# A change to a kernel

A Trainium2 kernel in Tile for eight cores. Each change is traced through the code before it is run; then its result is given, and at the end why.

## The inputs

From the reference program:

~~~python
D_MODEL = 1024
BATCH = 1
SEQ = 128
DEPTH = 2
DEC_BATCH = 1
DEC_SEQ = 512
PAST_LEN = 128
GRID_W = 64
MIX_WIDTH = D_MODEL
A_WIDTH = MIX_WIDTH // 2
A_HEADS = 4
A_DV = A_WIDTH // A_HEADS
A_DK = A_DV
QK = A_HEADS * A_DK
CONV_K = 3
DELTA_CHUNK = 64
B_WIDTH = MIX_WIDTH // 4
B_GROUPS = 4
B_GC = B_WIDTH // B_GROUPS
SGU_CHUNK = 128
C_WIDTH = MIX_WIDTH - A_WIDTH - B_WIDTH
POOL_WINDOWS = (2, 4, 8, 16)
C_GC = C_WIDTH // len(POOL_WINDOWS)
IN_SPLITS = (QK, QK, A_WIDTH, A_WIDTH, 2 * A_HEADS, 2 * A_HEADS, B_WIDTH, B_WIDTH, C_WIDTH)
IN_COLS = sum(IN_SPLITS)
FF_HIDDEN = ((8 * D_MODEL // 3 + 255) // 256) * 256
N_MOD = 6
EPS = 1e-6
kernel_name = 'hybrid_delta_sgu_pool_dit_step'
_first_inputs = setup_float32
_narrow_inputs = setup_float32
~~~

The reference program's inputs, by name, type and shape, before any split over the cores:

~~~text
x_prompt: bfloat16 [1, 128, 1024]
x_sample: bfloat16 [1, 512, 1024]
state_delta: bfloat16 [1, 2, 2, 4, 128, 128]
c: bfloat16 [1, 1024]
c_ctx: bfloat16 [1024]
w_in: bfloat16 [2, 1024, 2832]
conv_w: bfloat16 [2, 3, 1536]
a_log: bfloat16 [2, 2, 4]
dt_bias: bfloat16 [2, 2, 4]
delta_norm_g: bfloat16 [2, 128]
sgu_norm_g: bfloat16 [2, 256]
w_spatial: bfloat16 [2, 4, 128, 128]
b_spatial: bfloat16 [2, 4, 128]
w_pool: bfloat16 [2, 4, 64, 64]
pool_scale: bfloat16 [2, 256]
w_out: bfloat16 [2, 1024, 1024]
norm1_g: bfloat16 [2, 1024]
norm2_g: bfloat16 [2, 1024]
w_mod: bfloat16 [2, 1024, 6144]
b_mod: bfloat16 [2, 6144]
w_gu: bfloat16 [2, 1024, 5632]
w_down: bfloat16 [2, 2816, 1024]
norm_f: bfloat16 [1024]
~~~

## The kernel

This version passes the check below. Parts that the changes do not touch are left out, as marked.

~~~python
import numpy as np
import ml_dtypes
from concourse import mybir, bass
BF = mybir.dt.bfloat16
F32 = mybir.dt.float32
AF = mybir.ActivationFunctionType
ALU = mybir.AluOpType
AX = mybir.AxisListType
GRP = [list(range(8))]
# ... lines 10 to 15 stand in the diff
    hd = ("core_a", "core_b")
    return {
        "x_prompt": (None, a8, None),
        "x_sample": (None, a8, None),
        "state_delta": (None, None, "hbm", hd, None, None),
        "w_down": (None, a8, None),
        "w_spatial": (None, hd, None, None),
        "b_spatial": (None, hd, None),
        "w_pool": (None, hd, None, "hbm"),
        "norm1_g": (None, a8),
        "norm2_g": (None, a8),
        "pool_scale": (None, a8),
        "sgu_norm_g": (None, a8),
        "a_log": (None, "hbm", hd),
        "dt_bias": (None, "hbm", hd),
    }
def _consts():
    i = np.arange(128)
    tri0 = (i[:, None] <= i[None]).astype(np.float64)
    cols = [tri0, (1 - tri0) * NEG]
    cols.append(-1.0 * ((i[:, None] // 2 == i[None] // 2) & (i[:, None] % 2 == 0) & (i[None] % 2 == 1)))
    for l in range(1, 7):
        b = 1 << l
        sel = [c for c in range(128) if (c // b) % 2 == 0]
        cols.append(-1.0 * ((i[:, None] // (2 * b) == i[None, sel] // (2 * b)) & ((i[:, None] // b) % 2 == 1)))
    cdir = np.concatenate(cols, axis=1).astype(ml_dtypes.bfloat16)
    ident = np.eye(128).astype(ml_dtypes.bfloat16)
    pool = np.zeros((4, 128, 256))
    for g, win in enumerate((2, 4, 8, 16)):
        for which, seg in enumerate((64, 128)):
            for t in range(128):
                s0 = (t // seg) * seg
                p = t - s0
                lo = min(max(p - win // 2, 0), seg)
                hi = min(max(p + win - win // 2, 0), seg)
                pool[g, s0 + lo:s0 + hi, which * 128 + t] += 1.0 / (hi - lo)
# ... lines 52 to 59 left out
def kernel(tc, ins, outs):
    nc = tc.nc
    V, A, G, T, SP = nc.vector, nc.scalar, nc.gpsimd, nc.tensor, nc.sync
# ... lines 63 to 75 left out
    with ExitStack() as es:
        P = es.enter_context(tc.sbuf_pool(name="persist", bufs=1))
        W2 = es.enter_context(tc.sbuf_pool(name="work", bufs=2))
        W1 = es.enter_context(tc.sbuf_pool(name="work1", bufs=1))
# ... lines 80 to 82 left out
        def big(nm):
            return PB.tile([128, 1024], F32, name=nm, tag="big")
        def sm(nm):
            return PS.tile([128, 512], F32, name=nm, tag="sm")
        def pt(shape, dt, nm, tag=None):
            return P.tile(shape, dt, name=nm, tag=tag or nm)
# ... lines 89 to 96 left out
        I = Iw[:]
# ... lines 98 to 103 left out
        poolm = pt([128, 256], BF, "poolm")
        per = pt([128, 4], F32, "per")
        pec = pt([128, 256], F32, "pec")
        dm = pt([128, 2], F32, "dm")
# ... lines 108 to 117 left out
        def act(*a, **kw):
            return chained(lambda: A.activation(*a, **kw))
# ... lines 120 to 127 left out
        def expset():
            chained(lambda: A.preload_act_table_set("natural_log_exp_and_others"))
        def siluset():
            chained(lambda: A.preload_act_table_set("silu_and_others"))
        SP.dma_start(out=stA[0:8, :], in_=ins["c"][0].rearrange("(a b) -> a b", b=128))
        SP.dma_start(out=stA[8:16, :], in_=ins["c_ctx"][:].rearrange("(a b) -> a b", b=128))
        A.dma_start(out=Iw[:], in_=id_d[:, :])
        A.dma_start(out=xl[0:64, :], in_=ins["x_sample"][0])
        A.dma_start(out=xl[64:80, :], in_=ins["x_prompt"][0])
        A.dma_start(out=pec[:], in_=col_d[:, :])
# ... lines 138 to 146 left out
        G.dma_start(out=stA[28:30, :], in_=ins["norm1_g"][:, :])
        G.dma_start(out=stA[30:32, :], in_=ins["norm2_g"][:, :])
# ... lines 149 to 155 left out
        SP.dma_start(out=dm[:], in_=dir_d[ds(hf, 1), :, :].rearrange("a p n -> (a p) n"))
        JJ = pt([128, 2, 128], BF, "JJ")
        G.dma_start(out=cd[:], in_=cdir_d[:, :])
        G.dma_start(out=adt[:, 0:2], in_=ins["a_log"][:, :, :].flatten().partition_broadcast(128))
        G.dma_start(out=adt[:, 2:4], in_=ins["dt_bias"][:, :, :].flatten().partition_broadcast(128))
        G.dma_start(out=stB[0:8, :], in_=ins["norm_f"][:].rearrange("(a b) -> a b", b=128))
        G.dma_start(out=stB[26:28, :], in_=ins["delta_norm_g"][:, :])
        G.dma_start(out=stB[28:30, 32:64], in_=ins["pool_scale"][:, :])
        G.dma_start(out=stB[28:30, 96:128], in_=ins["pool_scale"][:, :])
        G.dma_start(out=stB[30:32, :], in_=ins["b_spatial"][:, 0, :])
# ... lines 166 to 168 left out
        V.memset(epc[:], EPS)
        epo = pt([128, 1], F32, "epo")
        V.memset(epo[:], EPS * EPS * 128)
# ... lines 172 to 187 left out
        SP.dma_start(out=poolm[:], in_=pool_d[ds(hh, 1), :, :].rearrange("a p n -> (a p) n"))
        def xchg(o, i, **kw):
            xchgs([(o, i)], **kw)
        def xchgs(pairs, **kw):
            with tc.collective(replica_groups=GRP, shared_outs=[o for o, _ in pairs], sems=1) as cc:
# ... lines 193 to 196 left out
                cc.wait_inc(recv, inc, acquire=[o for o, _ in pairs])
        def xchgs_each(items):
            with tc.collective(replica_groups=GRP, shared_outs=[o for o, _, _ in items], sems=len(items)) as cc:
                incs = [cc.remote_dma_broadcast_einops(o, i, remote_sem=cc.sems[n], **kw) for n, (o, i, kw) in enumerate(items)]
                for n, (o, _, _) in enumerate(items):
                    cc.wait_inc(cc.sems[n], incs[n], acquire=[o])
        def pair(nm):
            return big(nm)
        def blk(ps, f):
            o = (f // 4) * 512 + (f % 4) * 80
            return ps[:, o:o + 80]
# ... lines 208 to 227 left out
        pm = sm("pm0")
# ... lines 229 to 267 left out
        def send(nm, hh_):
            XA = [(pt([128, 4, 512], BF, f"XS{i}{nm}", f"XS{i}"), pt([128, 4, 128], BF, f"XP{i}{nm}", f"XP{i}")) for i in range(2)]
            aps = [[t[:] for t in x] for x in XA]
            with tc.collective(replica_groups=GRP, shared_outs=aps[0] + aps[1], sems=2) as cc:
                incs = []
                for i in range(2):
                    incs.append(sum(cc.remote_dma_broadcast_einops(r8k(XA[i][j]), hh_[i][j][:], remote_sem=cc.sems[i], repeat="R p k f -> S p k R f") for j in range(2)))
# ... lines 275 to 278 left out
        def warm(dep):
            pwm = sm("pwm")
# ... lines 281 to 284 left out
        zer = pt([128, 512], BF, "zer")
# ... lines 286 to 303 left out
        def r8(ap):
            return ap.rearrange("p (r n) -> p r n", r=8)
        def proj(ps, w, c0, c1, XA_, ks=range(8)):
# ... lines 307 to 313 left out
        ep = pt([128, 8, 3, 80], BF, "ep")
        ysd = pt([128, 5, 128], BF, "ysd")
        V.memset(ysd[:], 0.0)
        stp = pt([128, 2, 128], BF, "stp")
# ... lines 318 to 332 left out
        pv = pt([128, 32], F32, "pv")
        V.tensor_copy(pv[:], pst2[:, 0:32])
        ea = pt([128, 2], F32, "ea")
# ... lines 336 to 375 left out
        G.dma_start(out=sng[:], in_=ins["sgu_norm_g"][:, :].flatten().partition_broadcast(128))
        G.dma_start(out=wsp[:], in_=ins["w_spatial"][:, 0].rearrange("l t s -> t l s"))
        G.dma_start(out=wpl[:], in_=ins["w_pool"][:, 0].rearrange("l c d -> c l d"))
        G.dma_start(out=s0[:], in_=ins["state_delta"][0, :, 0, 0].rearrange("l k e -> k l e"))
        def load_wo(l):
# ... lines 381 to 385 left out
            for d_ in range(2):
                for i_, r0 in enumerate((512, 768)):
                    o_ = d_ * 64 + i_ * 32
                    SP.dma_start(out=b_[o_:o_ + 32], in_=wov[r0:r0 + 256, :].rearrange("(h d p) n -> d p h n", d=2, p=32)[d_])
            SP.dma_start(out=a_[:], in_=wov[0:512, :].rearrange("(r p) n -> p r n", p=128))
            return a_, b_
        def load_ff(l):
            gv = ins["w_gu"][l].rearrange("(k p) n -> p k n", p=128)
            g_ = pt([128, 8, 704], BF, f"wg{l}", "wg")
            d_ = pt([128, 3, 1024], BF, f"wd{l}", "wd")
            after(g_[:, 0, 0:1])
            after(g_[:, 0, 352:353])
            after(d_[:, 0, 0:1])
            after(d_[0:96, 2, 0:1])
            SP.dma_start(out=g_[:, :, 0:352], in_=gv[:, :, ds(pid * 352, 352)])
            SP.dma_start(out=g_[:, :, 352:704], in_=gv[:, :, ds(2816 + pid * 352, 352)])
            SP.dma_start(out=d_[:, 0:2, :], in_=ins["w_down"][l][0:256, :].rearrange("(k p) n -> p k n", p=128))
            SP.dma_start(out=d_[0:96, 2, :], in_=ins["w_down"][l][256:352, :])
            return g_, d_
        def late_consts():
            diags(1)
            sgh = pt([128, 64], F32, "sgh")
            V.tensor_scalar(sgh[:], sng[:], 0.5, None, ALU.mult)
            bsh = pt([128, 2], F32, "bsh")
            V.tensor_scalar(bsh[:], pv[:, 30:32], 0.5, None, ALU.mult)
            pws = sm("pws")
            for l in range(2):
                T.matmul(pws[:, l * 128:(l + 1) * 128], lhsT=wsp[:, l, :], rhs=I, start=True, stop=True)
            wsT = pt([128, 2, 128], BF, "wsT")
            V.tensor_copy(wsT[:], pws[:, 0:256].rearrange("p (l n) -> p l n", l=2))
            wp2 = pt([64, 2, 128], BF, "wp2")
            V.memset(wp2[:], 0.0)
            for d_ in range(2):
                V.tensor_scalar(wp2[:, :, d_ * 64 + 32:d_ * 64 + 64], wpl[:], dm[0:64, d_:d_ + 1], None, ALU.mult)
            return sgh, bsh, wsT, wp2
# ... lines 421 to 426 left out
        GR = ((0, 3), (3, 5))
        a2a = dict(rearrange="R p S f -> S p R f")
        gather = dict(repeat="R p f -> S p R f")
        def mods(l, pm, o):
            modmm(pm, o * 2, slabs[l * 4 + o])
        def mods_out(l, pm):
            n, b0 = (4, 0) if l == 0 else (6, 4)
            m = pt([128, n, 2], F32, f"ml{l}")
            V.tensor_tensor(m[:], pm[:, 0:2 * n].rearrange("p (a s) -> p a s", s=2), mb_[:, b0:b0 + n].unsqueeze(2).to_broadcast([128, n, 2]), ALU.add)
            V.tensor_tensor(m[:], m[:], mg_[:, b0:b0 + n].unsqueeze(2).to_broadcast([128, n, 2]), ALU.mult)
            ML_ = pt([128, 8, 2 * n], F32, f"ML{l}")
            return ML_[:], m[:].rearrange("p a b -> p (a b)"), gather
# ... lines 439 to 441 left out
        def mixer_body(l, w, gw, XA_):
            def u5(ap):
                return ap.rearrange("p (u n) -> p u n", n=128)
            qts = {}
            def sel_a(c, ps, parts=(0, 1)):
                if c not in qts:
                    qts[c] = W2.tile([128, 640], BF, name="qt", tag="qt")
                for i in parts:
                    o, n = ((0, 512), (512, 128))[i]
                    A.activation(qts[c][:, o:o + n], ps[:, o:o + n], AF.Identity, scale=dm[:, 0:1])
            def sel_v(c, ps, parts=(0, 1)):
                for i in parts:
                    if i == 0:
                        V.scalar_tensor_tensor(qf[c][:, 1:513], ps[:, 511::-1], dm[:, 1:2], qts[c][:, 0:512], ALU.mult, ALU.add)
                    else:
                        V.scalar_tensor_tensor(qf[c][:, 515:643], ps[:, 639:511:-1], dm[:, 1:2], qts[c][:, 512:640], ALU.mult, ALU.add)
            def conv_feat(c, pc, tps=range(3)):
                for tp_ in tps:
                    D = dg[:, l * 9 + c * 3 + tp_, :]
                    T.matmul(pc[:, 0:512], lhsT=D, rhs=qf[c][:, tp_:tp_ + 512], start=(tp_ == 0), stop=(tp_ == 2))
                    T.matmul(pc[:, 512:640], lhsT=D, rhs=qf[c][:, 514 + tp_:514 + tp_ + 128], start=(tp_ == 0), stop=(tp_ == 2))
# ... lines 463 to 467 left out
            def pj(ps, c, k0, k1):
                proj(ps, w, c * 128, c * 128 + 128, XA_, range(k0, k1))
# ... lines 470 to 473 left out
            def tok(t, k0, k1):
                if k0 == 0:
                    ptm_[t] = sm("ptm")
                for k in range(k0, k1):
                    T.matmul(ptm_[t][:, 0:160], lhsT=lhx(t, k), rhs=w[:, k, 528:688], start=(k == 0), stop=(k == 7))
            def tok_out(t, eng):
                if eng is A:
                    A.copy(tm[:, t, :], ptm_[t][:, 0:160])
                else:
                    V.tensor_copy(tm[:, t, :], ptm_[t][:, 0:160])
            psk = big("psk")
            pj(psk, 1, 0, 8)
            sel_a(1, psk, (0,))
            sel_v(1, psk, (0,))
            sel_a(1, psk, (1,))
            pgt = sm("pgt")
# ... lines 490 to 493 left out
            V.tensor_tensor(gt[:], pgt[:, 0:10].rearrange("p (t g) -> p g t", g=2), dtb[:, l, :].unsqueeze(2).to_broadcast([128, 2, 5]), ALU.add)
            ab = W2.tile([128, 2, 5], F32, name="ab", tag="ab")
            V.scalar_tensor_tensor(ab[:], gt[:], -1.0, gt[:], ALU.mult, ALU.max)
            sel_v(1, psk, (1,))
            act(ab[:], ab[:], AF.Exp, scale=-1.0)
            act(ab[:], ab[:], AF.Ln, bias=1.0)
            siluset()
            psq = big("psq")
            pj(psq, 0, 0, 5)
            V.scalar_tensor_tensor(ab[:], gt[:], 0.0, ab[:], ALU.max, ALU.add)
            V.tensor_tensor(ab[:], ab[:], cfc[:, l, :].unsqueeze(2).to_broadcast([128, 2, 5]), ALU.mult)
# ... lines 505 to 507 left out
            pc = big("pcf")
            conv_feat(1, pc)
            kc = pt([128, 640], BF, "kc")
            act(kc[:], pc[:, 0:640], AF.Silu)
            expset()
            pj(psq, 0, 5, 8)
            hlv = hl_[:].rearrange("p h c t -> p (h c) t")
            pgf = sm("pgf")
# ... lines 516 to 525 left out
            V.tensor_tensor(lb[:, 0], lb[:, 0], lb[:, 1], ALU.add)
            pgc = sm("pgc")
# ... lines 528 to 533 left out
            ex = W2.tile([128, 3, 5], F32, name="ex", tag="ex")
            V.tensor_tensor(ex[:, 1, :], gcs[:, 1], gcs[:, 0], ALU.subtract)
            pE = big("pE")
            for u0, nu in ((0, 4), (4, 1)):
                T.matmul(u5(pE[:, u0 * 128:(u0 + nu) * 128]), lhsT=I, rhs=mneg.unsqueeze(1).to_broadcast([128, nu, 128]), start=True, stop=False)
                for u in range(u0, u0 + nu):
                    for hl in range(2):
                        T.matmul(pE[:, u * 128:(u + 1) * 128], lhsT=ghl[:, hl, u:u + 1].to_broadcast([128, 128]), rhs=tri, start=False,
                                 stop=(hl == 1 and u == u0 + nu - 1))
            sqk = W1.tile([128, 640], BF, name="sqk", tag="sqk")
            V.tensor_tensor(sqk[:], kc[:], kc[:], ALU.mult)
            qraw = W1.tile([128, 640], BF, name="qraw", tag="qraw")
            V.tensor_copy(qraw[:], psq[:, 0:640])
            pn = sm("pn")
            for t in range(5):
                T.matmul(pn[:, t:t + 1], lhsT=sqk[:, t * 128:(t + 1) * 128], rhs=ones[:, 0:1], start=True, stop=True)
            pG = sm("pG")
            for u in range(4):
                for hl in range(2):
                    T.matmul(pG[:, u * 128:(u + 1) * 128], lhsT=ghl[:, hl, u:u + 1].to_broadcast([128, 128]), rhs=tri, start=(hl == 0), stop=(hl == 1))
            pkk = big("pkk")
            for t in range(5):
                ks = kc[:, t * 128:(t + 1) * 128]
                T.matmul(pkk[:, t * 128:(t + 1) * 128], lhsT=ks, rhs=ks, start=True, stop=True)
            lnn = W2.tile([128, 5], F32, name="lnn", tag="lnn")
            lcj = W2.tile([128, 2, 5], F32, name="lcj", tag="lcj")
            act(lnn[:], pn[:, 0:5], AF.Ln, bias=epc[:, 0:1])
            eg = pt([128, 512], BF, "eg")
            act(eg[:], pG[:], AF.Exp)
            tok(0, 0, 8)
            V.tensor_tensor(lcj[:, 0], lb[:, 0, :], lnn[:], ALU.subtract)
            V.tensor_tensor(lcj[:, 1], lcj[:, 0], gcs[:, 0], ALU.subtract)
            V.tensor_tensor(ex[:, 1, :], ex[:, 1, :], lcj[:, 0], ALU.add)
            tok_out(0, V)
            tok(1, 0, 8)
            dec = pt([128, 5, 128], BF, "dec")
            for t in range(5):
                act(dec[:, t, :], pE[:, t * 128:(t + 1) * 128], AF.Exp, bias=lcj[:, 1, t:t + 1])
            act(ex[:, 0, :], gcs[:, 0], AF.Exp)
            act(ex[:, 1, :], ex[:, 1, :], AF.Exp)
            act(ex[:, 2, :], gcs[:, 1], AF.Exp)
            rn0 = W2.tile([128, 5], F32, name="rn0", tag="rn0")
            act(rn0[:], lnn[:], AF.Exp, scale=0.5)
            siluset()
            X = pt([128, 5, 128], BF, "X")
            U = pt([128, 5, 128], BF, "U")
            TT = pt([128, 5, 128], BF, "TT")
# ... lines 581 to 604 stand in the diff
            G.tensor_tensor(kd[:], ktm[:], ex[:, 1, :].unsqueeze(2).to_broadcast([128, 5, 128]), ALU.mult)
            for o, n, f0, f1 in ((1, 512, 511, None), (515, 128, 639, 511)):
                q0 = W1.tile([128, n], BF, name=f"q0{n}", tag=f"q0{n}")
                G.tensor_scalar(q0[:], qraw[:, o - 1 if n == 512 else 512:640 if n == 128 else 512], dm[:, 0:1], None, ALU.mult)
                q1 = W1.tile([128, n], BF, name=f"q1{n}", tag=f"q1{n}")
                G.tensor_scalar(q1[:], qraw[:, f0:f1:-1], dm[:, 1:2], None, ALU.mult)
                G.tensor_tensor(qf[0][:, o:o + n], q0[:], q1[:], ALU.add)
            res = {}
            g1 = W1.tile([128, 5, 96], F32, name="g1", tag="g1")
            th = W1.tile([128, 5, 96], F32, name="th", tag="th")
            gl = pt([128, 5, 96], F32, "gl")
            gx = tm[:, :, 0:96]
            vn = W1.tile([128, 5, 32], BF, name="vn", tag="vn")
            vtm0 = pt([128, 5, 128], BF, "vtm0")
            vtm = pt([128, 5, 128], BF, "vtm")
            Am = pt([128, 3, 128], BF, "Am")
            def v_conv(t):
                if t == 0:
                    res["pcv"] = big("pcv")
                conv_tok(2, res["pcv"], t)
            def v_silu():
                act(vtm0[:], u5(res["pcv"][:, 0:640]), AF.Silu)
                G.tensor_tensor(vtm[:], vtm0[:], rn0[:].unsqueeze(2).to_broadcast([128, 5, 128]), ALU.mult)
            def gelu_sq():
                A.activation(g1[:], gx, AF.Square, scale=0.044715 ** 0.5)
            def gelu_arg():
                V.scalar_tensor_tensor(g1[:], g1[:], 1.0, gx, ALU.add, ALU.mult)
            def gelu_tanh():
# ... lines 633 to 638 stand in the diff
            def sgu_norm():
                rv = W2.tile([128, 5], F32, name="rv", tag="rv")
                V.tensor_reduce(rv[:], res["s2"][:], axis=AX.X, op=ALU.add)
                V.tensor_scalar(rv[:], rv[:], 1.0 / 64, 4 * EPS, ALU.mult, ALU.add)
# ... lines 643 to 670 stand in the diff
            def hcs(tl, b, sel, u0, u1):
                return tl[:, u0:u1].rearrange("p u (g two b) -> p u g two b", two=2, b=b)[:, :, :, sel, :]
            def hc1(tl, u, b, sel):
                return tl[:, u, :].rearrange("p (g two b) -> p g two b", two=2, b=b)[:, :, sel, :]
            for lv in range(1, 7):
# ... lines 676 to 707 stand in the diff
            pw = sm("pw")
            for t in range(4):
# ... lines 710 to 755 stand in the diff
                if i < 3:
# ... lines 757 to 834 stand in the diff
            for t in range(5):
# ... lines 836 to 841 stand in the diff
            if l == 0:
                items.append(mitem)
            else:
# ... lines 845 to 850 stand in the diff
            if l == 1:
                for l_ in range(2):
                    for d_ in range(2):
                        SP.dma_start(out=outs[2][0, l_, d_].rearrange("h k e -> k h e"),
                                     in_=sta[:].rearrange("p (h d) f -> p h d f", d=2)[:, :, d_, l_ * 128:(l_ + 1) * 128])
            eav = EA[:].rearrange("p (h d) n -> p h d n", d=2)
            oav = OA[:].rearrange("p (h d) n -> p h d n", d=2)
            po = sm("po")
            os_ = W1.tile([128, 4, 80], BF, name="os", tag="os")
            V.tensor_tensor(os_[:], oav[:, :, 0, :], oav[:, :, 1, :], ALU.add)
            so = W1.tile([128, 4, 80], BF, name="so", tag="so")
            A.activation(so[:], os_[:], AF.Square)
            T.matmul(po[:, 0:320], lhsT=ones[:], rhs=so[:].rearrange("p h n -> p (h n)"), start=True, stop=False, skip_group_check=True)
            T.matmul(po[:, 0:320].rearrange("p (h n) -> p h n", h=4), lhsT=ones[:], rhs=eav[:, :, 0, 160:240], start=False, stop=True, skip_group_check=True)
            eb = W1.tile([128, 4, 80], BF, name="eb", tag="eb")
            V.tensor_tensor(eb[:], eav[:, :, 0, 80:160], eav[:, :, 1, 80:160], ALU.add)
            ro = W1.tile([128, 4, 80], F32, name="ro", tag="ro")
            act(ro[:], po[:, 0:320].rearrange("p (h n) -> p h n", h=4), AF.Ln, bias=epo[:, 0:1], scale=1.0 / 128)
            act(ro[:], ro[:], AF.Exp, scale=-0.5)
            og = W1.tile([128, 4, 80], F32, name="og", tag="og")
            V.tensor_tensor(og[:], os_[:], eav[:, :, 0, 0:80], ALU.mult)
            yh = W1.tile([128, 4, 80], BF, name="yh", tag="yh")
            V.tensor_tensor(yh[:], og[:], ro[:], ALU.mult)
            pmx = pair("pmx")
            for f in range(8):
                for h_ in range(4):
                    T.matmul(blk(pmx, f), lhsT=wo[1][:, h_, f * 128:(f + 1) * 128], rhs=eb[:, h_, :], start=(f % 4 == 0 and h_ == 0), stop=True, skip_group_check=True)
            for f in range(8):
                for h_ in range(4):
                    acc(blk(pmx, f), wo[0][:, h_, f * 128:(f + 1) * 128], yh[:, h_, :])
            add_x(gcol, [half(pmx, 0), half(pmx, 1)])
        def ffn(XA_, wgd_, gc):
            g_, d_ = wgd_
            acts = []
            for j, (c0, n) in enumerate(((0, 128), (128, 128), (256, 96))):
                pg = big("pg")
                pu = big("pu")
# ... lines 888 to 895 left out
                act(sg[0:n, :], pg[0:n, 0:640], AF.Silu)
                ac = pt([128, 640], BF, f"ac{j}")
                V.tensor_tensor(ac[0:n, :], pu[0:n, 0:640], sg[0:n, :], ALU.mult)
                acts.append((ac, n))
            expset()
            drs = []
            for h_ in range(2):
                dp = pt([128, 8, 320], BF, f"dp{h_}")
                for q_ in range(4):
                    f = h_ * 4 + q_
                    pdn = big("pdn")
                    for k, (ac, n) in enumerate(acts):
                        T.matmul(pdn[:, 0:512], lhsT=d_[0:n, k, f * 128:(f + 1) * 128], rhs=ac[0:n, 0:512], start=(k == 0), stop=(k == 2))
                        T.matmul(pdn[:, 512:640], lhsT=d_[0:n, k, f * 128:(f + 1) * 128], rhs=ac[0:n, 512:640], start=(k == 0), stop=(k == 2))
                    o0 = q_ * 80
                    if q_ % 2 == 0:
                        A.activation(dp[:, :, o0:o0 + 64], r8(pdn[:, 0:512]), AF.Identity, scale=gc[:, f, 0:1])
                        V.tensor_scalar(dp[:, :, o0 + 64:o0 + 80], r8(pdn[:, 512:640]), gc[:, f, 1:2], None, ALU.mult)
                    else:
                        V.tensor_scalar(dp[:, :, o0:o0 + 64], r8(pdn[:, 0:512]), gc[:, f, 0:1], None, ALU.mult)
                        A.activation(dp[:, :, o0 + 64:o0 + 80], r8(pdn[:, 512:640]), AF.Identity, scale=gc[:, f, 1:2])
                dr = pt([128, 8, 320], BF, f"dr{h_}", f"XS{h_}")
                xchg(dr[:], dp[:], rearrange="R p S f -> S p R f")
                drs.append(dr)
            psu = pair("psu")
            for h_ in range(2):
                for R_ in range(8):
                    T.matmul(psu[:, h_ * 512:h_ * 512 + 320], lhsT=I, rhs=drs[h_][:, R_, :], start=(R_ == 0), stop=(R_ == 7))
            for h_ in range(2):
                s_ = slice(h_ * 4, h_ * 4 + 4)
                V.tensor_tensor(xf[:, s_, :], xf[:, s_, :], half(psu, h_), ALU.add)
        MLs = [None, None]
        late = None
        for l in range(2):
            if l == 0:
                late = late_consts()
# ... lines 932 to 936 left out
            if l == 0:
                G.tensor_copy(gate[:], XA[1][1][:, 0, 0:1])
# ... lines 939 to 945 left out
            if l == 0:
                pm = sm("pm2")
                for o_ in range(6):
                    mods(1, pm, o_)
                mitem = mods_out(1, pm)
                xchgs_each([mitem])
                MLs[1] = mitem[0]
            ffn(XA, wgd, M[:, :, o + 4:o + 6])
            if l == 0:
# ... lines 955 to 957 left out
                G.tensor_copy(gate[:], XA[1][1][:, 0, 0:1])
                wgd = load_ff(1)
        xa = W1.tile([128, 8, 80], BF, name="xb", tag="xb")
        for h_ in range(2):
            k_ = slice(h_ * 4, h_ * 4 + 4)
            V.tensor_tensor(xa[:, k_], xf[:, k_], pv[:, h_ * 4:h_ * 4 + 4].unsqueeze(2).to_broadcast([128, 4, 80]), ALU.mult)
        sq = W1.tile([128, 8, 80], BF, name="sqx", tag="sqx")
        for h_ in range(2):
            A.activation(sq[:, h_ * 4:h_ * 4 + 4, :], xf[:, h_ * 4:h_ * 4 + 4, :], AF.Square)
        pss = sm("pssf")
# ... lines 968 to 970 left out
        act(rt[:], pss[0:80, 0:1], AF.Ln, bias=epc[0:80, 0:1], scale=1.0 / 1024)
        act(rt[:], rt[:], AF.Exp, scale=-0.5)
        yts, YAs = [], []
        pxt = big("pxt")
        for h_ in range(2):
            for q_ in range(4):
                T.matmul(pxt[0:80, h_ * 512 + q_ * 128:h_ * 512 + (q_ + 1) * 128], lhsT=xa[:, h_ * 4 + q_, :], rhs=I, start=True, stop=True)
            yt = W2.tile([80, 512], BF, name="yt", tag="yt")
            if h_ == 0:
                A.activation(yt[:], pxt[0:80, 0:512], AF.Identity, scale=rt[:, 0:1])
            else:
                V.tensor_scalar(yt[:], pxt[0:80, 512:1024], rt[:, 0:1], None, ALU.mult)
            yts.append(yt)
            YAs.append(pt([80, 8, 512], BF, f"YA{h_}", ("woA", "woB")[h_]))
        xchgs_each([(YAs[h_][:], yts[h_][:], dict(repeat="R p f -> S p R f")) for h_ in range(2)])
        for h_ in range(2):
            SP.dma_start(out=outs[1][0][:, h_ * 512:(h_ + 1) * 512].rearrange("(r p) f -> p r f", p=64), in_=YAs[h_][0:64])
            A.dma_start(out=outs[0][0][:, h_ * 512:(h_ + 1) * 512].rearrange("(r p) f -> p r f", p=16), in_=YAs[h_][64:80])
~~~

## The check

Each version is built for the chip and then run in the instruction-level simulator with its race detector on. The run must end, and the outputs must be finite and agree with the reference within bounds. A version can fail by a data race, a semaphore race, a deadlock, NaN or inf, wrong values, a read of memory that it has not written, or a refusal by the build. The simulator fills memory that was never written with NaN and refuses most reads of bytes that still belong to an earlier tile. Tile gives a tile its slot at its first write; tiles of one tag take their slots in the order in which the code first writes them, while other ready work may be reordered; a deadlock over slots is found when the kernel is built.

## Change 1, to the kernel above

~~~diff
--- before.py
+++ after.py
@@ -10,6 +10,7 @@
 EPS = 1e-6
 NEG = -30000.0
 NSLAB = 10
+NMID = 6
 NWARM = 8
 def input_shard_spec():
     a8 = ("core_a", "core_b", "hbm")
@@ -581,24 +582,29 @@
             tA = [big("tA"), big("tB")]
             for u0, u1 in GR:
                 V.tensor_tensor(U[:, u0:u1], u5(pkk[:, u0 * 128:u1 * 128]), dec[:, u0:u1], ALU.mult)
+            tok(2, 0, 8)
+            tok_out(1, V)
             for u0, u1 in GR:
                 V.tensor_tensor(X[:, u0:u1], U[:, u0:u1], nm1.unsqueeze(1).to_broadcast([128, u1 - u0, 128]), ALU.mult)
-            tok(2, 0, 8)
+            tok(3, 0, 8)
             for g, (u0, u1) in enumerate(GR):
                 for t in range(u0, u1):
                     o = tA[g][:, (t - u0) * 128:(t - u0 + 1) * 128]
                     T.matmul(o, lhsT=X[:, t, :], rhs=I, start=True, stop=False)
                     T.matmul(o, lhsT=I, rhs=I, start=False, stop=True)
+            tok_out(2, A)
             for g, (u0, u1) in enumerate(GR):
                 V.tensor_copy(TT[:, u0:u1], u5(tA[g][:, 0:(u1 - u0) * 128]))
+            tok(4, 0, 8)
+            for g, (u0, u1) in enumerate(GR):
                 V.tensor_tensor(X[:, u0:u1], X[:, u0:u1], I.unsqueeze(1).to_broadcast([128, u1 - u0, 128]), ALU.add)
+            tok_out(3, A)
+            tok_out(4, A)
             pkT = big("pkT")
             for t in range(5):
                 T.matmul(pkT[:, t * 128:(t + 1) * 128], lhsT=kc[:, t * 128:(t + 1) * 128], rhs=I, start=True, stop=True)
             ktm = pt([128, 5, 128], BF, "ktm")
             A.copy(ktm[:], u5(pkT[:, 0:640]))
-            tok_out(1, A)
-            tok_out(2, A)
             Kt = pt([128, 4, 128], BF, "Kt")
             kd = pt([128, 5, 128], BF, "kd")
             G.tensor_tensor(Kt[:], ktm[:, 0:4, :], ex[:, 0, 0:4].unsqueeze(2).to_broadcast([128, 4, 128]), ALU.mult)
@@ -633,6 +639,7 @@
                 act(th[:], g1[:], AF.Tanh, scale=0.7978845608028654)
             def gelu_out():
                 V.scalar_tensor_tensor(gl[:], th[:], 1.0, gx, ALU.add, ALU.mult)
+            def s_sq():
                 s2 = W1.tile([128, 5, 64], F32, name="s2", tag="s2")
                 A.activation(s2[:], gl[:, :, 0:64], AF.Square)
                 res["s2"] = s2
@@ -643,28 +650,24 @@
                 G.tensor_tensor(rv[:], rv[:], mhalf[:], ALU.pow)
                 G.tensor_tensor(vn[:], gl[:, :, 0:32], rv[:].unsqueeze(2).to_broadcast([128, 5, 32]), ALU.mult)
             def cross_mm():
-                pA = sm("pA")
+                res["psv"] = big("psv")
                 for t in range(3):
-                    T.matmul(pA[:, t * 128:(t + 1) * 128], lhsT=kc[:, (t + 1) * 128:(t + 2) * 128], rhs=kc[:, t * 128:(t + 1) * 128], start=True, stop=True)
-                res["pA"] = pA
+                    T.matmul(res["psv"][:, 640 + t * 128:640 + (t + 1) * 128], lhsT=kc[:, (t + 1) * 128:(t + 2) * 128], rhs=kc[:, t * 128:(t + 1) * 128], start=True, stop=True)
             def cross_out():
                 for t in range(3):
-                    A.activation(Am[:, t, :], res["pA"][:, t * 128:(t + 1) * 128], AF.Identity, scale=ex[:, 0, t + 1:t + 2])
+                    A.activation(Am[:, t, :], res["psv"][:, 640 + t * 128:640 + (t + 1) * 128], AF.Identity, scale=ex[:, 0, t + 1:t + 2])
             L = lambda f, *a: (lambda: f(*a))
             def v_mm(k0, k1):
-                if k0 == 0:
-                    res["psv"] = big("psv")
                 pj(res["psv"], 2, k0, k1)
             def pool_in():
                 ppb = W1.tile([128, 5, 64], BF, name="ppb", tag="ppb")
                 G.tensor_copy(ppb[:], tm[:, :, 96:160])
                 res["ppb"] = ppb
-            fa = {1: [L(v_mm, 0, 2)], 2: [L(v_mm, 3, 5)], 3: [L(v_mm, 6, 8)], 4: [L(tok, 3, 4, 8), L(tok_out, 3, A)],
-                  5: [L(v_conv, 2), L(v_conv, 3), L(v_conv, 4)], 6: [L(tok, 4, 4, 8), L(tok_out, 4, A)]}
-            fb = {1: [L(v_mm, 2, 3)], 2: [L(v_mm, 5, 6)], 3: [L(tok, 3, 0, 4)], 4: [L(v_conv, 0), L(v_conv, 1), cross_mm, cross_out],
-                  5: [L(tok, 4, 0, 4)], 6: []}
-            ea = {1: [], 2: [], 3: [L(lambda: sel_a(2, res["psv"]))], 4: [], 5: [v_silu], 6: []}
-            ev = {1: [], 2: [], 3: [L(lambda: sel_v(2, res["psv"]))], 4: [], 5: [], 6: []}
+            fa = {1: [cross_mm, L(v_mm, 0, 2)], 2: [L(v_mm, 3, 5)], 3: [L(v_mm, 6, 8)], 4: [], 5: [L(v_conv, 1), L(v_conv, 2)], 6: []}
+            fb = {1: [L(v_mm, 2, 3)], 2: [L(v_mm, 5, 6)], 3: [], 4: [L(v_conv, 0)], 5: [L(v_conv, 3), L(v_conv, 4), v_silu], 6: []}
+            ea = {1: [gelu_sq], 2: [gelu_tanh], 3: [L(lambda: sel_a(2, res["psv"])), s_sq], 4: [cross_out], 5: [], 6: []}
+            ev = {1: [gelu_arg], 2: [gelu_out], 3: [L(lambda: sel_v(2, res["psv"]))], 4: [sgu_norm], 5: [], 6: []}
+            pool_in()
             def run(d, lv):
                 for f in d[lv]:
                     f()
@@ -676,32 +679,37 @@
                 b = 1 << lv
                 ng = 64 // b
                 h_ = Hn[lv - 1]
-                def pvg(g, o):
+                def pvw(ps, g, o):
                     u0, u1 = GR[g]
-                    return tA[g][:, o:o + (u1 - u0) * 64].rearrange("p (u g b) -> p u g b", u=u1 - u0, b=b)
-                def pv1(g, o, u):
+                    return ps[:, o:o + (u1 - u0) * 64].rearrange("p (u g b) -> p u g b", u=u1 - u0, b=b)
+                def pv1(ps, g, o, u):
                     o += (u - GR[g][0]) * 64
-                    return tA[g][:, o:o + 64].rearrange("p (g b) -> p g b", b=b)
+                    return ps[:, o:o + 64].rearrange("p (g b) -> p g b", b=b)
+                pT2 = []
                 for g, (u0, u1) in enumerate(GR):
                     for u in range(u0, u1):
-                        T.matmul(pv1(g, 0, u), lhsT=U[:, u, :], rhs=hc1(TT, u, b, 0), start=True, stop=True)
-                    V.tensor_tensor(hcs(h_, b, 0, u0, u1), pvg(g, 0),
+                        T.matmul(pv1(tA[g], g, 0, u), lhsT=U[:, u, :], rhs=hc1(TT, u, b, 0), start=True, stop=True)
+                    V.tensor_tensor(hcs(h_, b, 0, u0, u1), pvw(tA[g], g, 0),
                                     nml(lv).rearrange("p (g b) -> p g b", b=b).unsqueeze(1).to_broadcast([128, u1 - u0, ng, b]), ALU.mult)
                     if lv < 6:
-                        T.matmul(pvg(g, 512), lhsT=I, rhs=hcs(TT, b, 0, u0, u1), start=True, stop=True)
+                        pT2.append(sm("pT2"))
+                        T.matmul(pvw(pT2[g], g, 0), lhsT=I, rhs=hcs(TT, b, 0, u0, u1), start=True, stop=True)
                 run(fa, lv)
                 if lv < 6:
                     for g, (u0, u1) in enumerate(GR):
                         for u in range(u0, u1):
-                            T.matmul(pv1(g, 512, u), lhsT=X[:, u, :], rhs=hc1(h_, u, b, 0), start=False, stop=True, skip_group_check=True)
-                        A.copy(hcs(TT, b, 0, u0, u1), pvg(g, 512))
+                            T.matmul(pv1(pT2[g], g, 0, u), lhsT=X[:, u, :], rhs=hc1(h_, u, b, 0), start=False, stop=True, skip_group_check=True)
+                        A.copy(hcs(TT, b, 0, u0, u1), pvw(pT2[g], g, 0))
                 for g, (u0, u1) in enumerate(GR):
                     for u in range(u0, u1):
-                        T.matmul(pv1(g, 0 if lv == 6 else 192, u), lhsT=h_[:, u, :], rhs=hc1(X, u, b, 1), start=True, stop=True)
-                    V.tensor_tensor(hcs(X, b, 1, u0, u1), hcs(X, b, 1, u0, u1), pvg(g, 0 if lv == 6 else 192), ALU.add)
+                        T.matmul(pv1(tA[g], g, 192, u), lhsT=h_[:, u, :], rhs=hc1(X, u, b, 1), start=True, stop=True)
+                    V.tensor_tensor(hcs(X, b, 1, u0, u1), hcs(X, b, 1, u0, u1), pvw(tA[g], g, 192), ALU.add)
                 run(ea, lv)
                 run(ev, lv)
                 run(fb, lv)
+            def acc(o, lhsT, rhs):
+                return T.matmul(o, lhsT=lhsT, rhs=rhs, start=False, stop=True, skip_group_check=True)
+            sgh, bsh, wsT, wp2 = late
             pK = sm("pK")
             for t in range(3):
                 T.matmul(pK[:, t * 128:(t + 1) * 128], lhsT=Am[:, t, :], rhs=X[:, t + 1, :], start=True, stop=True)
@@ -710,46 +718,36 @@
                 T.matmul(pw[:, t * 128:(t + 1) * 128], lhsT=Kt[:, t, :], rhs=X[:, t, :], start=True, stop=True)
             nx1 = W2.tile([128, 5], F32, name="nx1", tag="nx1")
             G.tensor_scalar(nx1[:], ex[:, 1, :], -1.0, None, ALU.mult)
-            Gm = pt([128, 3, 128], BF, "Gm")
-            for t in range(3):
-                A.activation(Gm[:, t, :], pK[:, t * 128:(t + 1) * 128], AF.Identity, scale=nx1[:, t:t + 1])
             wTa = pt([128, 4, 128], BF, "wTa")
             V.tensor_scalar(wTa[:, 0, :], pw[:, 0:128], -1.0, None, ALU.mult)
             for t in range(1, 4):
                 V.tensor_scalar(wTa[:, t, :], pw[:, t * 128:(t + 1) * 128], ex[:, 2, t - 1:t], -1.0, ALU.mult, ALU.mult)
-            pzo = big("pzo")
+            Gm = pt([128, 3, 128], BF, "Gm")
+            for t in range(3):
+                A.activation(Gm[:, t, :], pK[:, t * 128:(t + 1) * 128], AF.Identity, scale=nx1[:, t:t + 1])
+            pzt = big("pzt")
             def pz(i):
-                return pzo[:, i * 128:(i + 1) * 128]
-            def acc(o, lhsT, rhs):
-                return T.matmul(o, lhsT=lhsT, rhs=rhs, start=False, stop=True, skip_group_check=True)
+                return pzt[:, i * 128:(i + 1) * 128]
             S = s0[:, l, :]
             T.matmul(pz(0), lhsT=X[:, 0, :], rhs=vtm[:, 0, :], start=True, stop=True, skip_group_check=True)
-            acc(pz(0), wTa[:, 0, :], S)
             for i in range(1, 4):
                 acc(pz(i), X[:, i, :], vtm[:, i, :])
+            pcq = big("pcq")
+            conv_feat(0, pcq, (0, 1))
+            acc(pz(0), wTa[:, 0, :], S)
             acc(pz(1), wTa[:, 1, :], S)
-            pp = sm("pp")
-            T.matmul(pp[:, 0:128], lhsT=X[:, 4, :], rhs=vtm[:, 4, :], start=True, stop=True)
-            pcq = big("pcq")
-            conv_feat(0, pcq)
+            conv_feat(0, pcq, (2,))
             qc = pt([128, 640], BF, "qc")
             act(qc[:], pcq[:, 0:640], AF.Silu)
-            gelu_sq()
-            gelu_arg()
-            gelu_tanh()
-            gelu_out()
-            sgu_norm()
-            pool_in()
-            A.activation(ep[:, :, 2, 0:64], r8(qc[:, 0:512]), AF.Square, scale=(EPS * 128 * 128) ** 0.5)
-            A.activation(ep[:, :, 2, 64:80], r8(qc[:, 512:640]), AF.Square, scale=(EPS * 128 * 128) ** 0.5)
             psz = big("psz")
-            Ss = [S]
-            vts = []
             qkd = pt([128, 5, 128], BF, "qkd")
             qd = pt([128, 512], BF, "qd")
             vtp = W2.tile([128, 128], BF, name="vtp", tag="vtp")
-            pm = None
-            for i in range(4):
+            sg1 = W1.tile([128, 5, 32], F32, name="sg1", tag="sg1")
+            ys = W1.tile([128, 5, 32], BF, name="ys", tag="ys")
+            Ss = [S]
+            vts = []
+            def step(i):
                 vt = pt([128, 128], BF, f"vt{i}")
                 V.tensor_copy(vt[:], pz(i))
                 vts.append(vt)
@@ -757,78 +755,79 @@
                     acc(pz(i + 1), Gm[:, i, :], vt[:])
                     pS = sm("pS")
                     T.matmul(pS[:, 0:128], lhsT=kd[:, i, :], rhs=vt[:], start=True, stop=True)
-                    Sn = pt([128, 128], BF, f"S{i}")
-                    V.scalar_tensor_tensor(Sn[:], Ss[i], ex[:, 2, i:i + 1], pS[:, 0:128], ALU.mult, ALU.add)
-                    Ss.append(Sn[:])
-                    if i == 0:
-                        V.tensor_copy(vtp[:], pp[:, 0:128])
-                        pkq = big("pkq")
-                        for t in range(5):
-                            T.matmul(pkq[:, t * 128:(t + 1) * 128], lhsT=kc[:, t * 128:(t + 1) * 128], rhs=qc[:, t * 128:(t + 1) * 128], start=True, stop=True)
-                        pj(psz, 3, 0, 2)
-                    if i:
-                        pj(psz, 3, 2 * i, 2 * i + 2)
-                    if i == 1:
-                        V.tensor_tensor(qkd[:], u5(pkq[:, 0:640]), dec[:], ALU.mult)
-                        G.tensor_tensor(qd[:], qc[:, 0:512], eg[:], ALU.mult)
-                    if i < 2:
-                        acc(pz(i + 2), wTa[:, i + 2, :], Ss[i + 1])
-            pS = sm("pSp")
-            T.matmul(pS[:, 0:128], lhsT=kd[:, 4, :], rhs=vtp[:], start=True, stop=True)
-            T.matmul(pS[:, 128:256], lhsT=vtp[:], rhs=qkd[:, 4, :], start=True, stop=True)
-            poB = sm("poB")
-            op = pt([128, 8, 80], BF, "op")
-            opv = op[:, :, 0:64].rearrange("p (u r) n -> p u r n", r=2)
-            oreg = {1: pzo[:, 512:640], 2: pzo[:, 640:768], 0: poB[:, 0:128], 3: poB[:, 128:256]}
+                    return pS
+            def state(i, pS):
+                Sn = pt([128, 128], BF, f"S{i}")
+                V.scalar_tensor_tensor(Sn[:], Ss[i], ex[:, 2, i:i + 1], pS[:, 0:128], ALU.mult, ALU.add)
+                Ss.append(Sn[:])
+                if i < 2:
+                    acc(pz(i + 2), wTa[:, i + 2, :], Sn[:])
+            pS = step(0)
+            pp = sm("pp")
+            T.matmul(pp[:, 0:128], lhsT=X[:, 4, :], rhs=vtm[:, 4, :], start=True, stop=True)
+            T.matmul(pp[:, 256:416].rearrange("p (t c) -> p t c", t=5), lhsT=wsT[:, l, :], rhs=vn[:], start=True, stop=True)
+            pj(psz, 3, 0, 2)
+            state(0, pS)
+            pS = step(1)
+            V.tensor_copy(vtp[:], pp[:, 0:128])
+            V.tensor_tensor(sg1[:], pp[:, 256:416].rearrange("p (t c) -> p t c", t=5), sgh[:, l * 32:(l + 1) * 32].unsqueeze(1).to_broadcast([128, 5, 32]), ALU.mult)
+            pkq = big("pkq")
+            for t in range(5):
+                T.matmul(pkq[:, t * 128:(t + 1) * 128], lhsT=kc[:, t * 128:(t + 1) * 128], rhs=qc[:, t * 128:(t + 1) * 128], start=True, stop=True)
+            pj(psz, 3, 2, 4)
+            state(1, pS)
+            pS = step(2)
+            V.tensor_tensor(qkd[:], u5(pkq[:, 0:640]), dec[:], ALU.mult)
+            G.tensor_tensor(qd[:], qc[:, 0:512], eg[:], ALU.mult)
+            pj(psz, 3, 4, 8)
+            state(2, pS)
+            step(3)
+            zs = W1.tile([128, 640], BF, name="zs", tag="zs")
+            act(zs[:], psz[:, 0:640], AF.Silu)
+            expset()
+            V.scalar_tensor_tensor(ys[:], sg1[:], bsh[:, l:l + 1], gl[:, :, 64:96], ALU.add, ALU.mult)
+            for d_ in range(2):
+                G.tensor_scalar(ysd[:, :, d_ * 64:d_ * 64 + 32], ys[:], dm[:, d_:d_ + 1], None, ALU.mult)
+            G.tensor_scalar(ep[:, :, 0, 0:64], r8(zs[:, 0:512]), pv[:, 26 + l:27 + l], None, ALU.mult)
+            G.tensor_scalar(ep[:, :, 0, 64:80], r8(zs[:, 512:640]), pv[:, 26 + l:27 + l], None, ALU.mult)
+            ppl = big("ppl")
+            for t in range(5):
+                T.matmul(ppl[0:64, t * 128:(t + 1) * 128], lhsT=res["ppb"][:, t, :], rhs=poolm[:, (0 if t < 4 else 128):(128 if t < 4 else 256)], start=True, stop=True)
+            pd = W1.tile([64, 640], BF, name="pd", tag="pd")
+            V.tensor_copy(pd[:], ppl[0:64, 0:640])
+            poA = sm("poA")
+            oreg = {1: poA[:, 0:128], 2: poA[:, 128:256]}
             def o_mm(i):
                 T.matmul(oreg[i], lhsT=Ss[i], rhs=qd[:, i * 128:(i + 1) * 128], start=True, stop=False)
                 T.matmul(oreg[i], lhsT=vts[i][:], rhs=qkd[:, i, :], start=False, stop=True)
+            op = pt([128, 8, 80], BF, "op")
+            opv = op[:, :, 0:64].rearrange("p (u r) n -> p u r n", r=2)
             otp = W1.tile([128, 128], BF, name="otp", tag="otp")
             otA = W1.tile([128, 256], BF, name="otA", tag="otA")
             otB = W1.tile([128, 256], BF, name="otB", tag="otB")
-            def flip(ps, lo, nat, u_lo, u_hi):
-                rev = ps[:, lo + 255:lo - 1 if lo else None:-1]
+            def flip(ps, nat, u_lo, u_hi):
+                rev = ps[:, 255::-1]
                 for j, u in enumerate((u_lo, u_hi)):
                     V.scalar_tensor_tensor(opv[:, u], rev[:, j * 128:(j + 1) * 128].rearrange("p (r n) -> p r n", r=2), dm[:, 1:2],
                                            nat[:, j * 128:(j + 1) * 128].rearrange("p (r n) -> p r n", r=2), ALU.mult, ALU.add)
             o_mm(1)
             o_mm(2)
-            A.activation(otA[:], pzo[:, 512:768], AF.Identity, scale=dm[:, 0:1])
+            A.activation(otA[:], poA[:, 0:256], AF.Identity, scale=dm[:, 0:1])
+            poB = sm("poB")
+            oreg.update({0: poB[:, 0:128], 3: poB[:, 128:256]})
             o_mm(0)
             o_mm(3)
             A.activation(otB[:], poB[:, 0:256], AF.Identity, scale=dm[:, 0:1])
-            A.activation(otp[:], pS[:, 128:256], AF.Identity, scale=dm[:, 0:1])
-            flip(pzo, 512, otA, 1, 2)
-            V.scalar_tensor_tensor(op[:, :, 64:80], pS[:, 255:127:-1].rearrange("p (r n) -> p r n", n=16), dm[:, 1:2],
+            flip(poA, otA, 1, 2)
+            flip(poB, otB, 0, 3)
+            pSp = sm("pSp")
+            T.matmul(pSp[:, 0:128], lhsT=vtp[:], rhs=qkd[:, 4, :], start=True, stop=True)
+            T.matmul(pSp[:, 128:256], lhsT=kd[:, 4, :], rhs=vtp[:], start=True, stop=True)
+            A.activation(otp[:], pSp[:, 0:128], AF.Identity, scale=dm[:, 0:1])
+            V.scalar_tensor_tensor(op[:, :, 64:80], pSp[:, 127::-1].rearrange("p (r n) -> p r n", n=16), dm[:, 1:2],
                                    otp[:].rearrange("p (r n) -> p r n", n=16), ALU.mult, ALU.add)
-            flip(poB, 0, otB, 0, 3)
-            pj(psz, 3, 6, 8)
-            zs = W1.tile([128, 640], BF, name="zs", tag="zs")
-            act(zs[:], psz[:, 0:640], AF.Silu)
-            expset()
-            G.tensor_scalar(ep[:, :, 0, 0:64], r8(zs[:, 0:512]), pv[:, 26 + l:27 + l], None, ALU.mult)
-            G.tensor_scalar(ep[:, :, 0, 64:80], r8(zs[:, 512:640]), pv[:, 26 + l:27 + l], None, ALU.mult)
-            A.copy(stp[:, l, :], pS[:, 0:128])
-            sgh, bsh, wsT, wp2 = late
-            ppb = res["ppb"]
-            ppl = big("ppl")
-            for t in range(5):
-                T.matmul(ppl[0:64, t * 128:(t + 1) * 128], lhsT=ppb[:, t, :], rhs=poolm[:, (0 if t < 4 else 128):(128 if t < 4 else 256)], start=True, stop=True)
-            pd = W1.tile([64, 640], BF, name="pd", tag="pd")
-            A.copy(pd[:], ppl[0:64, 0:640])
-            psg = big("psg")
-            T.matmul(psg[:, 0:160].rearrange("p (t c) -> p t c", t=5), lhsT=wsT[:, l, :], rhs=vn[:], start=True, stop=True)
-            sg1 = W1.tile([128, 5, 32], F32, name="sg1", tag="sg1")
-            V.tensor_tensor(sg1[:], psg[:, 0:160].rearrange("p (t c) -> p t c", t=5), sgh[:, l * 32:(l + 1) * 32].unsqueeze(1).to_broadcast([128, 5, 32]), ALU.mult)
-            ys = W1.tile([128, 5, 32], BF, name="ys", tag="ys")
-            V.scalar_tensor_tensor(ys[:], sg1[:], bsh[:, l:l + 1], gl[:, :, 64:96], ALU.add, ALU.mult)
-            for d_ in range(2):
-                G.tensor_scalar(ysd[:, :, d_ * 64:d_ * 64 + 32], ys[:], dm[:, d_:d_ + 1], None, ALU.mult)
-            if l == 0:
-                pm = sm("pm1")
-                for o in range(4):
-                    mods(0, pm, o)
-                mitem = mods_out(0, pm)
+            A.activation(ep[:, :, 2, 0:64], r8(qc[:, 0:512]), AF.Square, scale=(EPS * 128 * 128) ** 0.5)
+            A.activation(ep[:, :, 2, 64:80], r8(qc[:, 512:640]), AF.Square, scale=(EPS * 128 * 128) ** 0.5)
             pY = big("pY")
             T.matmul(pY[:, 0:512], lhsT=wp2[:, l, :], rhs=pd[:, 0:512], start=True, stop=True, skip_group_check=True)
             T.matmul(pY[:, 512:640], lhsT=wp2[:, l, :], rhs=pd[:, 512:640], start=True, stop=True, skip_group_check=True)
@@ -836,6 +835,12 @@
                 acc(pY[:, t * 128:(t + 1) * 128], ysd[:, t, :], I)
             A.activation(ep[:, :, 1, 0:64], r8(pY[:, 0:512]), AF.Identity, scale=pv[:, 28 + l:29 + l])
             A.activation(ep[:, :, 1, 64:80], r8(pY[:, 512:640]), AF.Identity, scale=pv[:, 28 + l:29 + l])
+            A.copy(stp[:, l, :], pSp[:, 128:256])
+            if l == 0:
+                pm = sm("pm1")
+                for o in range(4):
+                    mods(0, pm, o)
+                mitem = mods_out(0, pm)
             EA = pt([128, 8, 240], BF, "EA")
             OA = pt([128, 8, 80], BF, "OA")
             items = [(OA[:], op[:], a2a), (EA[:], ep[:].rearrange("p s a n -> p s (a n)"), a2a)]
@@ -845,6 +850,9 @@
                 sta = pt([128, 8, 256], BF, "sta", "dp0")
                 items.append((sta[:], stp[:].rearrange("p l e -> p (l e)"), gather))
             xchgs_each(items)
+            pwm = sm("pwm")
+            for _ in range(NMID):
+                T.matmul(pwm[:], lhsT=I, rhs=zer[:], start=True, stop=True)
             if l == 0:
                 MLs[0] = mitem[0]
             gcol = full(MLs[0][:, :, 0:2] if l == 0 else MLs[1][:, :, 4:6], "gf", W2)
~~~

### Trace

1. Hunks, in diff order.
 - `NMID = 6` is a new constant.
 - Token projections: `tok(2..4)` become whole 0..8 runs with early `tok_out`. They touch `ptm` (tag `sm`) and `tm`.
 - `s_sq` is split out of `gelu_out`.
 - `cross_mm` now writes `psv[:, 640:1024]` (tag `big`) instead of `pA` (tag `sm`).
 - Tables `fa/fb/ea/ev` are rewritten and `pool_in()` moves before the levels.
 - In the levels, the `TT` update moves from `tA[g][:, 512:]` to new `sm` tiles `pT2`; the X update always uses column 192.
 - `pzo` becomes `pzt`, using 512 columns only. The scan is split into `step` and `state`; the `wsT` product sits in `pp[:, 256:416]`.
 - Outputs use `poA`, `poB`, `pSp`; the halves of `pSp` are swapped.
 - `mods(0)` moves later, and `pwm` with six matmuls follows the exchange.

2. Slot counts. The pool lines are left out. `big` is 4096 bytes per partition, two 2 KiB banks; `sm` is one bank. The old levels keep `tA`, `tB` and `psv` or `pcv` live, so `big` has at least three slots. With eight banks, three `big` slots and two `sm` slots are the tight case assumed below.

3. Do the token projections starve on two `sm` slots? Order of first writes: `pn`, `pG`, ptm0, ptm1, ptm2, ptm3, ptm4. `pn` ends with `act(lnn[:], pn...)`, `pG` with `act(eg[:], pG[:]...)`. ptm2 takes the slot freed by `tok_out(0, V)`. ptm3 comes after `tok_out(1, V)`, ptm4 after `tok_out(2, A)`. Every drain is written before the claim it frees, and none reads a later matmul.

4. Levels, `sm`. At lv=1, `pT2[0]` and `pT2[1]` need ptm3 and ptm4 released; `tok_out(3, A)` and `tok_out(4, A)` precede. Each `A.copy(hcs(TT...), pvw(pT2[g]...))` releases its tile before level 2 claims it. At lv=5 the same holds; at lv=6 no tile is made. `fa/fb` no longer claim any `sm` tile, so nothing sits between the two.

5. Does the accumulation in `pT2` survive? The identity matmul with `start=True` sets the bits on 192 columns (g=0) or 128 (g=1). The `start=False` products then add. `run(fa, lv)` lies between, with starts in `psv` or `pcv`, which are other banks. The Trainium skill's PSUM page confines a clear to its own 2 KiB bank and quadrants, so the partial sum stands. In the levels, bank 0 of `tA` holds one-shot products only: 0..191 and 192..383.

6. `psv` bank 1 is shared: columns 640..1023 hold cross products, 512..639 the v projection. Could a cross `start=True` clear bits of the open v group? `fa = {1: [cross_mm, L(v_mm, 0, 2)]...` writes all three cross products first, each one matmul with start and stop. They need only `kc`, long ready, and the same slot that v needs. The v group opens afterwards and clears bits, not data, so 640..1023 keeps finished values. 640 + 384 = 1024 fits exactly, and no output crosses column 512.

7. `big` through the levels. `pkT` takes the third slot and is drained by `A.copy(ktm[:]...)`; `psv` follows in `fa[1]`. Its readers are `sel_a`, `sel_v` at level 3 and `cross_out` in `ea[4]`. `pcv` is first written by `v_conv(0)` in `fb[4]`, after `run(ea, lv)`. So `cross_out` precedes the claim, which excludes a slot cycle. `v_conv(1), (2)` run in `fa[5]`, then 3, 4 and `v_silu` in `fb[5]`: all five written before the read.

8. Gelu chain. Level 1: `gelu_sq`, then `gelu_arg`; level 2: tanh, then `gelu_out`; level 3: `s_sq`; level 4: `sgu_norm`. `gl` is written before `s2`, and `res["s2"]` before its use. `tm` is complete since all `tok_out` come earlier, so `pool_in` reads written data too. Activation tables: tanh lies after `siluset()` and before `expset()` in both versions, so the set in force for it does not change.

9. `pzt`. `pz(0)` with `start=True` clears bank 0; `acc(pz(i), X[:, i, :]...)` for 1..3 then overwrites columns with clear bits. No later start touches that bank. Could an `acc` go ahead of the clear? They write one bank of one tile, where Tile gives two TensorE instructions queue order, so no `acc` goes ahead of `pz(0)`.

10. Scan by hand.
 - i=0: vt0 reads pz(0) after `wTa[:, 0]`. Gm[0] goes into pz(1), and `state(0)` appends S0 and adds wTa[2] into pz(2).
 - i=1: vt1; Gm[1] into pz(2); `state(1)` adds wTa[3] into pz(3).
 - i=2: vt2; Gm[2] into pz(3); `state(2)` appends S2.
 - i=3: vt3 only.
 `Ss` ends with four entries, so `o_mm(3)` finds `Ss[3]`.
 V reads of pz(i) against T writes of pz(i+1) share a bank; Tile serialises two engines there.

11. `sm` in the scan: pK, pw, pS0, pp, pS1, pS2, poA, poB, pSp, pm1, pwm, po. pK is drained by `Gm`, pw by `wTa`. pS1 is claimed while pp is still live, but `state(0, pS)` precedes `step(1)` and frees pS0. The two readers of `pp` (`vtp`, `sg1`) precede `step(2)`. `state(2)` precedes poA. `flip(poA...)` and `otA` precede pSp, which needs poA's slot. pm1 takes poB's; pwm follows the `stp` copy and `mods_out`. No cycle appears.

12. `big` in the scan: pzt, pcq, psz, then pkq as a fourth claim. `act(qc[:], pcq...)` frees pcq first. pkq is drained by `qkd`, so ppl fits; `zs` and vt3 free the others before pY.

13. Shared one-shot banks. `pp` holds 0..127 and 256..415 by two closed matmuls; the second clear leaves data. `pSp` has `vtp, qkd` at 0..127 and `kd, vtp` at 128..255. `otp` reads 0:128, the flip reads `127::-1`, and `stp` reads 128:256, matching the swap. `flip` with `255::-1` reverses poA's 256 columns, so unit 1 takes region 2 and unit 2 region 1, as before.

14. Operands. GpSimd reads `qc`, `eg`, `ys`, `zs`, `tm`: all SBUF. Each V instruction has one PSUM tensor. `late` is unpacked after `late = late_consts()` in the l=0 trip. `ppb`, `wp2`, `pd`, `ysd`, `vn` are all written earlier. `conv_feat(0, pcq, (0, 1))` starts at tap 0 and `(2,)` stops; the matmuls between write pzt only.

15. `pwm` is written six times and never read. Its slot is reached after drains that do not depend on it, and `po` follows. The fill of `zer` is on a line left out.

16. SBUF tiles keep their names, tags and shapes; only PSUM users move. The riskiest new access is the shared `psv` bank. It is closed by `cross_mm` standing before `L(v_mm, 0, 2)` and `cross_out` in `ea[4]` before `v_conv(0)`. What remains open is the assumed slot count and the unprinted builder lines. The forecast is a pass.

Verdict before the run: it passes the check (chance of passing: 86 in 100).

### Result

The version passed the check.

## Why change 1 passed

A near version read memory that it had not written, or went out of bounds:

~~~text
concourse.bass_interp.WorkerFailure: Worker process crashed during simulation: 1 (exit code 1), 2 (exit code 1), 3 (exit code 1), 4 (exit code 1), 5 (exit code 1), 6 (exit code 1), 7 (exit code 1), 8 (exit code 1)
Worker 1 raised RuntimeError: Attempt to read data for psum tensor pcv_853 (id: 35) accessed memory that's potentially conflicting with
- psv_725 (line 85, id: 28)
~~~

From that version to this one:

~~~diff
--- before.py
+++ after.py
@@ -665,6 +665,6 @@
                 res["ppb"] = ppb
             fa = {1: [cross_mm, L(v_mm, 0, 2)], 2: [L(v_mm, 3, 5)], 3: [L(v_mm, 6, 8)], 4: [], 5: [L(v_conv, 1), L(v_conv, 2)], 6: []}
-            fb = {1: [L(v_mm, 2, 3)], 2: [L(v_mm, 5, 6)], 3: [], 4: [L(v_conv, 0)], 5: [L(v_conv, 3), L(v_conv, 4)], 6: []}
-            ea = {1: [gelu_sq], 2: [gelu_tanh], 3: [L(lambda: sel_a(2, res["psv"])), s_sq], 4: [cross_out], 5: [v_silu], 6: []}
+            fb = {1: [L(v_mm, 2, 3)], 2: [L(v_mm, 5, 6)], 3: [], 4: [L(v_conv, 0)], 5: [L(v_conv, 3), L(v_conv, 4), v_silu], 6: []}
+            ea = {1: [gelu_sq], 2: [gelu_tanh], 3: [L(lambda: sel_a(2, res["psv"])), s_sq], 4: [cross_out], 5: [], 6: []}
             ev = {1: [gelu_arg], 2: [gelu_out], 3: [L(lambda: sel_v(2, res["psv"]))], 4: [sgu_norm], 5: [], 6: []}
             pool_in()
~~~

`pcv` could most easily have broken. The change spreads its five token convolutions over three slots: `4: [L(v_conv, 0)]` in `fb`, `5: [L(v_conv, 1), L(v_conv, 2)]` in `fa`, and `5: [L(v_conv, 3), L(v_conv, 4), v_silu]` in `fb`. `v_silu` reads all of `pcv[:, 0:640]`. A level runs `fa`, then `ea`, then `ev`, then `fb`, so `v_silu` is safe only behind `L(v_conv, 4)` in `fb[5]`.

The near version kept `v_silu` in `ea[5]`, ahead of `v_conv(3)` and `v_conv(4)`. Its activation read columns that `pcv` had not yet written, likely 384 to 639 (`conv_tok` is not printed). The message fits: the read of `pcv_853` met memory of `psv_725`, the earlier tile of tag `big`. The settling rule comes from the check's description: the simulator refuses most reads of bytes that still belong to an earlier tile.

The earlier kernel also had `v_silu` in `ea[5]`, but its `fa[5]` held convolutions 2, 3 and 4, so all five came first.

The shared `psv` bank holds because `cross_mm` stands before `L(v_mm, 0, 2)`, and `cross_out` in `ea[4]` before `v_conv(0)`. The scan's four `pz` regions receive every addend before their `vt` copy.

The trace in hindsight. The forecast was right. Step 7 decided it, with "all five written before the read", which is exactly the order that the near version lacked. Step 16 ranked the `psv` bank as the riskiest access; the near run shows that the `pcv` order was the nearer danger, though step 7 had closed it. Three clauses are loose, and none bears on the verdict. Step 1 says that `tok(2..4)` become whole runs, but `tok(2, 0, 8)` was whole before; only `tok(3)` and `tok(4)` were split. Step 14 gives each V instruction one PSUM tensor; at most one is true, as the write of `ys` reads none. Step 16 says that only PSUM users move, but `pool_in` and the gelu chain move too and touch SBUF tiles alone; step 8 had covered their order. Steps 2, 3, 4, 7, 11, 12 and 15 rest on an assumed three `big` and two `sm` slots, since the pool lines are left out. The pass shows that the real counts suffice, not what they are. Step 7 also leans on `conv_tok`, and step 15 on the fill of `zer`, both unprinted. The pass settles these for the simulator only; a chip was not run.

To carry over. When a change spreads the writes of one PSUM tile over several scheduled slots, list each slot's run order and check that the whole-tile read comes after the last write, not merely in the same level.
